# A change to a kernel

A Trainium2 kernel in Tile for eight cores. Each change is traced through the code before it is run; then its result is given, and at the end why.

## The inputs

From the reference program:

~~~python
D_MODEL = 1024
BATCH = 1
SEQ = 256
DEPTH = 2
GRID_W = 64
CTX_LEN = 256
FNET_GROUPS = 4
FNET_CH = 64
D_FNET = FNET_GROUPS * FNET_CH
MLA_HEADS = 6
MLA_Q_RANK = 256
MLA_KV_RANK = 128
MLA_NOPE = 64
MLA_ROPE = 32
MLA_QK = MLA_NOPE + MLA_ROPE
MLA_V = 64
SWA_HEADS = 6
SWA_KV_HEADS = 2
SWA_HEAD_DIM = 64
WINDOW = 128
BLOCK = 128
Q_BLOCK = 128
D_MIX = D_FNET + MLA_HEADS * MLA_V + SWA_HEADS * SWA_HEAD_DIM
IN_SIZES = (D_FNET, MLA_Q_RANK, MLA_KV_RANK, MLA_ROPE,
            SWA_HEADS * SWA_HEAD_DIM, SWA_KV_HEADS * SWA_HEAD_DIM, SWA_KV_HEADS * SWA_HEAD_DIM)
D_IN = sum(IN_SIZES)
IN_SPLITS = tuple(int(v) for v in np.cumsum(IN_SIZES)[:-1])
N_EXPERTS = 16
N_EXPERT_GROUPS = 4
EXPERTS_PER_GROUP = N_EXPERTS // N_EXPERT_GROUPS
TOP_K = 2
D_EXPERT = 512
ROPE_THETA = 10000.0
EPS = 1e-6
kernel_name = "hybrid_dit_fnet_mla_swa_moe"
~~~

The reference program's inputs, by name, type and shape, before any split over the cores:

~~~text
x: bfloat16 [1, 256, 1024]
c: bfloat16 [1, 1024]
ctx: bfloat16 [1, 256, 1024]
c_ctx: bfloat16 [1024]
ada_w: bfloat16 [2, 1024, 6144]
ada_b: bfloat16 [2, 6144]
norm1_g: bfloat16 [2, 1024]
norm2_g: bfloat16 [2, 1024]
w_in: bfloat16 [2, 1024, 1312]
fnet_w: bfloat16 [2, 4, 64, 64]
mla_cq_g: bfloat16 [2, 256]
mla_ckv_g: bfloat16 [2, 128]
mla_w_uq: bfloat16 [2, 256, 576]
mla_w_uk: bfloat16 [2, 128, 384]
mla_w_uv: bfloat16 [2, 128, 384]
mla_q_g: bfloat16 [2, 96]
mla_k_g: bfloat16 [2, 96]
swa_q_g: bfloat16 [2, 64]
swa_k_g: bfloat16 [2, 64]
swa_sink: bfloat16 [2, 6]
w_out: bfloat16 [2, 1024, 1024]
router_w: bfloat16 [1024, 16]
router_b: bfloat16 [16]
exp_w_gate: bfloat16 [2, 16, 1024, 512]
exp_w_up: bfloat16 [2, 16, 1024, 512]
exp_w_down: bfloat16 [2, 16, 512, 1024]
~~~

## The kernel

This version passes the check below. Parts that the changes do not touch are left out, as marked.

~~~python
import numpy as np
import ml_dtypes
import concourse.bass as bass
from concourse import mybir
F32 = mybir.dt.float32
BF = mybir.dt.bfloat16
FH = mybir.dt.float16
AF = mybir.ActivationFunctionType
OP = mybir.AluOpType
AX = mybir.AxisListType
G8 = [list(range(8))]
EPS = 1e-6
# ... lines 13 to 25 left out
CB_ID, CB_ONE, CB_US, CB_M16, CB_IOTA, CB_EB, CB_EC, CB_M32, CB_QK, CB_Q, CB_END = (
    0, 128, 256, 384, 400, 528, 656, 784, 848, 976, 1104)
CF_INVN, CF_INVE, CF_EPS, CF_END = 0, 1, 2, 3
def _consts():
    cb = np.zeros((128, CB_END), np.float64)
    pb = np.zeros((8, 128, 768), np.float64)
    cb[:, CB_ID:CB_ID + 128] = np.eye(128)
    cb[:, CB_ONE:CB_ONE + 128] = 1.0
    cb[:, CB_US:CB_US + 128] = np.triu(np.ones((128, 128)), 1)
# ... lines 35 to 41 stand in the diff
            if j >= 2:
                cb[q, CB_EB + 32 * j + q] = 3e25
            cb[q, CB_EC + 32 * j + q] = 3e25
    i = np.arange(64)
    cc = np.cos(2 * np.pi * np.outer(i, i) / 64) / 8.0
    ss = -np.sin(2 * np.pi * np.outer(i, i) / 64) / 8.0
    for g in range(2):
        pb[:, 64 * g:64 * g + 64, 512 + 64 * g:576 + 64 * g] = cc
        pb[:, 64 * g:64 * g + 64, 640 + 64 * g:704 + 64 * g] = ss
    cb[0, CB_QK:CB_QK + 64] = 0.125
    cb[1, CB_QK + 64:CB_QK + 128] = 1.0
    cb[0, CB_Q:CB_Q + 128] = 0.125
    pf = np.zeros((8, 128, 192), np.float32)
    part = np.arange(128)
    R, p = part // 16, part % 16
    for core in range(8):
        n = 32 * core + np.arange(32)
        for b in range(4):
            m = 32 * R + 16 * (b % 2) + p
# ... lines 61 to 63 left out
        for b in range(2):
            kpos = 32 * R + 16 * b + p
            dist = np.abs(kpos[None, :] - n[:, None])
            pb[core, :32, 256 + 128 * b:256 + 128 * (b + 1)] = np.where(dist <= 128, 0.0, -32768.0)
        def table(d):
# ... lines 69 to 73 left out
            co, si = np.cos(ang), np.sin(ang)
# ... lines 75 to 78 left out
            return co, si * sg
        for d, o in ((32, 0), (64, 64)):
            co, si = table(d)
            for half in range(2):
                r = 64 * half
                pf[core, r:r + 32, o:o + d] = co
                pf[core, r:r + 32, o + d:o + 2 * d] = si
                pf[core, r + 32:r + 64, o:o + d] = 1.0
        pf[core, 0:64, 0:64] *= 8 * 96 ** -0.5
    bf = ml_dtypes.bfloat16
    hd = {1: [None, None, 0, 3], 2: [1, 4, 2, 5]}
    sh = np.zeros((7, 256), np.float64)
    for t in (1, 2):
        for j in range(4):
            h = hd[t][j]
            sh[6 if h is None else h, 128 * (t - 1) + 32 * j:128 * (t - 1) + 32 * j + 32] = 1.0
    return (cb.astype(bf), pb.reshape(1024, 768).astype(np.float16), pf.reshape(1024, 192), sh.astype(bf))
def kernel(tc, ins, outs):
    nc = tc.nc
    V, A, T, P, S = nc.vector, nc.scalar, nc.tensor, nc.gpsimd, nc.sync
# ... lines 99 to 104 left out
    with ExitStack() as es:
        cp = es.enter_context(tc.sbuf_pool(name="const", bufs=1))
        wp = es.enter_context(tc.sbuf_pool(name="wts", bufs=1))
        ap_ = es.enter_context(tc.sbuf_pool(name="act", bufs=1))
        ep = es.enter_context(tc.sbuf_pool(name="exw", bufs=6))
        tp = es.enter_context(tc.sbuf_pool(name="tmp", bufs=1))
        ps1 = es.enter_context(tc.psum_pool(name="ps1", bufs=6))
# ... lines 112 to 114 left out
        def b1(name, dt=F32):
            return ps1.tile([128, 512 if dt == F32 else 1024], dt, name=name, tag="b1")
        def b2(name):
            return ps2.tile([128, 1024], F32, name=name, tag="b2")
# ... lines 119 to 123 left out
        S.dma_start(out=cc_raw[:, 0:1], in_=ins["c"].rearrange("a (p o) -> (a p) o", o=1))
        S.dma_start(out=cc_raw[:, 1:2], in_=ins["c_ctx"].rearrange("(p o) -> p o", o=1))
# ... lines 126 to 128 left out
        cb = cp.tile([128, CB_END], BF, name="cb")
        cf = cp.tile([128, CF_END], F32, name="cf")
        vecs = cp.tile([128, 128], BF, name="vecs")
        vec2 = cp.tile([6, 128], BF, name="vec2")
        A.dma_start(out=xin[0:32, :], in_=ins["x"][0])
        A.dma_start(out=xin[32:64, :], in_=ins["ctx"][0])
        A.dma_start(out=cb[:, 0:256], in_=cb_d[:, 0:256])
# ... lines 136 to 145 left out
        kt = ap_.tile([128, 448], FH, name="kt")
# ... lines 147 to 149 left out
        def cbs(o, n=128, p=128):
            return cb[0:p, o:o + n]
        ident = cbs(CB_ID)
        idh = cp.tile([128, 128], FH, name="idh")
        ones = cbs(CB_ONE)
        win, wout, wuq, wuk, wuv, wg, wu, wd = {}, {}, {}, {}, {}, {}, {}, {}
        inflight = []
        gate = []
        zz = cp.tile([128, 256], FH, name="zz")
        V.memset(zz[:], 0.0)
        def warm(n):
            d = b1("warm_ps")
            for _ in range(n):
                T.matmul(d[:, 0:256], lhsT=zz[:, 0:128], rhs=zz[:], start=True, stop=True)
# ... lines 164 to 172 left out
        def load_win(l):
            win[l] = wp.tile([128, 8, 1312], BF, name="win%d" % l, tag="win")
            for i in range(8):
                wload(win[l][:, i], ins["w_in"][l, 128 * i:128 * i + 128])
        def load_mla(l):
            wuq[l] = wp.tile([128, 2, 576], BF, name="wuq%d" % l, tag="wuq")
            wload(wuq[l][:], ins["mla_w_uq"][l].rearrange("(c p) f -> p c f", p=128))
            wuk[l] = wp.tile([128, 384], BF, name="wuk%d" % l, tag="wuk")
# ... lines 181 to 183 left out
        def load_wout(l):
            wout[l] = wp.tile([128, 8, 1024], BF, name="wout%d" % l, tag="wout")
            src = ins["w_out"][l, 0:640].rearrange("(c p) f -> p c f", p=128)
            for i, n in ((0, 2), (2, 2), (4, 1)):
                wload(wout[l][:, i:i + n], src[:, i:i + n])
            for h in range(2):
                wload(wout[l][64 * h:64 * h + 64, 5:8], ins["w_out"][l, 640 + 192 * h:832 + 192 * h].rearrange("(i p) f -> p i f", p=64))
        EXP = [(0, "exp_w_gate", 8), (0, "exp_w_up", 8), (1, "exp_w_gate", 8), (1, "exp_w_up", 8), (0, "exp_w_down", 4), (1, "exp_w_down", 4)]
        def load_exp(l, which=range(6)):
            for k in which:
                e, nm, n = EXP[k]
                t = {"exp_w_gate": wg, "exp_w_up": wu, "exp_w_down": wd}[nm]
                t[l, e] = ep.tile([128, n, 4096 // n], BF, name="%s%d%d" % (nm, l, e), tag="ew")
                src = ins[nm][l, e].rearrange("(c p) f -> p c f", p=128)
                for i in range(4):
                    wload(t[l, e][:, i * n // 4:(i + 1) * n // 4], src[:, i * n // 4:(i + 1) * n // 4])
        def load_ada(part, l, a, b, tag):
            adaw[part] = wp.tile([128, b - a], BF, name="adaw%d" % part, tag=tag)
            for o in range(0, b - a, 1024):
                wload(adaw[part][:, o:o + 1024], ins["ada_w"][l, :, a + o:a + o + 1024])
        col = {}
        def phase(bufs, n):
            if "ctx" in col:
                col["ctx"].__exit__(None, None, None)
            col["ctx"] = tc.collective(replica_groups=G8, shared_outs=[b_[:] for b_ in bufs], sems=n)
            col["cc"] = col["ctx"].__enter__()
            col["i"] = 0
        def ag(dst, src, pat, mode="repeat"):
            cc = col["cc"]
            recv = cc.sems[col["i"]]
            col["i"] += 1
            inc = cc.remote_dma_broadcast_einops(dst, src, remote_sem=recv, sizes=({"p": 16} if "(R p)" in pat else None), **{mode: pat})
            cc.wait_inc(recv, inc, acquire=[dst])
        def attn_bufs(l):
            UA[l] = ap_.tile([128, 4, 256], FH, name="UA%d" % l, tag="UA")
            VA[l] = ap_.tile([128, 4, 512], FH, name="VA%d" % l, tag="big2")
# ... lines 220 to 223 left out
        UA, VA, KA, ade = {}, {}, {}, {}
# ... lines 225 to 228 left out
        P.dma_start(out=vecs[0:96, :], in_=ins["ada_b"].rearrange("l (r f) -> (l r) f", f=128))
        P.dma_start(out=vecs[96:112, :], in_=ins["norm1_g"].rearrange("l (r f) -> (l r) f", f=128))
        P.dma_start(out=vecs[112:128, :], in_=ins["norm2_g"].rearrange("l (r f) -> (l r) f", f=128))
        P.dma_start(out=vec2[0:4, :], in_=ins["mla_cq_g"].rearrange("l (r f) -> (l r) f", f=128))
        P.dma_start(out=vec2[4:6, :], in_=ins["mla_ckv_g"][:, :])
# ... lines 234 to 237 left out
        pf = cp.tile([128, 192], F32, name="pf")
# ... lines 239 to 256 left out
        V.tensor_tensor(csil[:], ctmp[:], cc_raw[:], op=OP.mult)
# ... lines 258 to 261 left out
        def ada_mm(part, n, lo=0, ps=None):
            if part == 0:
                warm(14)
            if ps is None:
                ps = b1("ada_ps")
            for i in range(lo, n):
                if part == 0 and i == 8:
                    warm(4)
# ... lines 270 to 272 left out
        def ada_send(part, ps, l, v0, nv):
            n = nv * 8
            mine = ap_.tile([128, 2 * n], F32, name="ada_m%d" % part, tag="ada_m")
            cpi = V.tensor_copy(mine[:], ps[:, 0:2 * n])
            if part == 0:
                dep(inflight[2], cpi.ins, "first exchange ahead of the weights")
            ev = ade[part]
            ag(ev[:], mine[:], "R p f -> S p R f")
            return lambda: ada_fin(part, ev, l, v0, nv)
        def ada_fin(part, ev, l, v0, nv):
            n = nv * 8
            dst = mod[:, l, v0:v0 + nv].rearrange("p v c s -> p (v c) s")
            bias = vT[:, 48 * l + 8 * v0:48 * l + 8 * (v0 + nv)].unsqueeze(2).to_broadcast([128, n, 2])
            E = V
            if part == 0:
                V.tensor_reduce(dst.rearrange("p a s -> p (a s)"), ev[:].rearrange("p r f -> p f r"), axis=AX.X, op=OP.add)
            else:
                E = P
                P.tensor_tensor(ev[:, 0:4], ev[:, 0:4], ev[:, 4:8], op=OP.add)
                P.tensor_tensor(ev[:, 0:2], ev[:, 0:2], ev[:, 2:4], op=OP.add)
                P.tensor_tensor(dst.rearrange("p a s -> p (a s)"), ev[:, 0], ev[:, 1], op=OP.add)
            E.tensor_tensor(dst, dst, bias, op=OP.add)
        modA = cp.tile([128, 2, 2, 8, 2], F32, name="modA")
        fin0 = ada(0, 0, 0, 2)
        xT = cp.tile([128, 8, 64], F32, name="xT")
        xps = b1("x_ps", BF)
        for c in range(8):
            T.transpose(xps[:, 64 * c:64 * c + 64], xin[:, 128 * c:128 * c + 128], cb[0:64, 0:64])
        V.tensor_copy(xT[:].rearrange("p c t -> p (c t)"), xps[:, 0:512])
        V.tensor_copy(idh[:], ident)
# ... lines 303 to 307 left out
        T.matmul(pt[:, 128:134], lhsT=vec2[:], rhs=cb[0:6, 0:6], start=True, stop=True)
        warm(5)
        V.tensor_copy(vT[:], pt[:, 0:128])
        V.tensor_copy(v2T[:], pt[:, 128:134])
        def mod_scale(l, which):
            g = vT[:, 96 + 16 * which + 8 * l:96 + 16 * which + 8 * l + 8].unsqueeze(2).to_broadcast([128, 8, 2])
            P.tensor_scalar(modA[:, l, which], mod[:, l, 3 * which + 1], 1.0, None, op0=OP.add)
            P.tensor_tensor(modA[:, l, which], modA[:, l, which], g, op=OP.mult)
        ropeM = cp.tile([128, 2, 2, 32], F32, name="ropeM")
        ropeS = cp.tile([128, 2, 2, 4, 64], F32, name="ropeS")
        gqk = cp.tile([96, 2], F32, name="gqk")
# ... lines 319 to 321 left out
        V.memset(gqk[:], 1.0)
        def gains(l):
            E = P if l else V
            ps = b1("g_ps")
            T.matmul(ps[:, 0:160], lhsT=cb[0:2, CB_QK:CB_QK + 128], rhs=gm[:, l, :], start=True, stop=True)
            T.matmul(ps[:, 160:224], lhsT=cb[0:2, CB_Q:CB_Q + 128], rhs=gm[:, l, 96:160], start=True, stop=True)
            T.matmul(ps[0:96, 224:226], lhsT=gm[:, l, 0:96], rhs=cb[0:2, 0:2], start=True, stop=True)
            gsb = tp.tile([128, 226], F32, name="gsb")
            V.tensor_copy(gsb[:, 0:224], ps[:, 0:224])
# ... lines 331 to 348 stand in the diff
                for k in range(2):
                    T.matmul(p2[:, 128 * (2 * t + k):128 * (2 * t + k) + 128], lhsT=pb[:, 512 + 128 * k:640 + 128 * k], rhs=bd[:, l, t], start=True, stop=True)
            A.activation(bdw[:, l].rearrange("p t k e -> p (t k e)"), p2[:], AF.Copy)
        def sinks():
            p3 = b1("sk_ps")
            for t in range(2):
                T.matmul(p3[:, 2 * t:2 * t + 2], lhsT=shs[:, 128 * t:128 * t + 128], rhs=sk[:], start=True, stop=True)
            V.tensor_copy(sinkc[:].rearrange("p t l -> p (t l)"), p3[:, 0:4])
            V.tensor_scalar(nsink[:], sinkc[:], -1.0, None, op0=OP.mult)
        qzi = {0: 0, 2: 1, 1: 2, 3: 3, 5: 4, 4: 5}
        TH = [[("m", 0), ("m", 1), ("m", 2), ("m", 3)], [("m", 4), ("m", 5), ("s", 0), ("s", 3)], [("s", 1), ("s", 4), ("s", 2), ("s", 5)]]
        def norm_first(dst):
            sq = tp.tile([128, 8, 64], BF, name="sq")
            A.activation(sq[:], xT[:], AF.Square, scale=1.0 / 32)
            xa = tp.tile([128, 8, 64], F32, name="xa", tag="w0")
            V.tensor_tensor(xa[:], xT[:], vT[:, 96:104].unsqueeze(2).to_broadcast([128, 8, 64]), op=OP.mult)
# ... lines 365 to 368 left out
            warm(14)
            A.activation(r[:], ss[:, 0:64], AF.Ln, bias=cf[:, CF_EPS:CF_EPS + 1])
            A.activation(r[:], r[:], AF.Exp, scale=-0.5)
            load_tables()
            V.tensor_tensor(xa[:], xa[:], r[:].unsqueeze(1).to_broadcast([128, 8, 64]), op=OP.mult)
            fin0()
            sc = tp.tile([128, 8, 2], F32, name="sc1")
            V.tensor_scalar(sc[:], mod[:, 0, 1], 1.0, None, op0=OP.add)
            v4 = lambda t: t.rearrange("p c (s t) -> p c s t", s=2)
            for h in range(2):
                bc = lambda m: m[:, 4 * h:4 * h + 4].unsqueeze(3).to_broadcast([128, 4, 2, 32])
                V.tensor_tensor(v4(xa[:, 4 * h:4 * h + 4]), v4(xa[:, 4 * h:4 * h + 4]), bc(sc), op=OP.mult)
                V.tensor_tensor(v4(dst[:, 4 * h:4 * h + 4]), v4(xa[:, 4 * h:4 * h + 4]), bc(mod[:, 0, 0]), op=OP.add)
        def norm_mod(l, which, n, dst, mid=None):
            ns = n // 32
            sq = tp.tile([128, 8, 64], BF, name="sq")
            A.activation(sq[:, :, 0:n], xT[:, :, 0:n], AF.Square, scale=1.0 / 32)
            xa = tp.tile([128, 8, 64], F32, name="xa", tag="w0")
            v4 = lambda t: t[:, :, 0:n].rearrange("p c (s t) -> p c s t", s=ns)
            bc = lambda m: m[:, :, 0:ns].unsqueeze(3).to_broadcast([128, 8, ns, 32])
            V.tensor_tensor(v4(xa), v4(xT), bc(modA[:, l, which]), op=OP.mult)
            ss = b1("ss_ps")
            for c in range(8):
                T.matmul(ss[:, 0:n], lhsT=ones, rhs=sq[:, c, 0:n], start=(c == 0), stop=(c == 7))
            if mid:
                mid()
            r = tp.tile([128, 64], F32, name="rst")
            rh = tp.tile([128, 64], F32, name="rsh")
            A.activation(r[:, 0:n], ss[:, 0:n], AF.Ln, bias=cf[:, CF_EPS:CF_EPS + 1])
# ... lines 398 to 413 stand in the diff
            nq = 32 if last else 64
            W = win[l]
            hT = ap_.tile([128, 8, 64], FH, name="hT", tag="hT")
            if last:
                norm_mod(l, 0, 64, hT, lambda: warm(8))
            else:
                norm_first(hT)
            ckp = b1("ck_ps")
            cqp = b1("cq_ps")
            sps = b1("s_ps")
            ups = b1("u_ps")
# ... lines 425 to 431 stand in the diff
                    A.dma_start(out=pb[:], in_=pb_d[bass.ds(pids[0] * 128, 128), :])
                    A.dma_start(out=cb[:, 256:CB_QK], in_=cb_d[:, 256:CB_QK])
                T.matmul(ckp[:, 0:64], lhsT=W[:, c, CKV0:CKV0 + 128], rhs=hl, start=st, stop=sp)
                for i in range(2):
                    T.matmul(cqp[:, 64 * i:64 * i + 64], lhsT=W[:, c, CQ0 + 128 * i:CQ0 + 128 * i + 128], rhs=hl, start=(st and i == 0), stop=sp, skip_group_check=True)
                qv = W[:, c, QS0:QS0 + 384].rearrange("p (j i d) -> p i j d", j=2, i=3)
                lo = sps[0:64, 0:256].rearrange("p (i j d) -> p i j d", i=2, j=2)
                up = sps[64:128, 0:256].rearrange("p (i j d) -> p i j d", i=2, j=2)
                T.matmul(lo, lhsT=hl, rhs=qv[:, 0:2], start=st, stop=sp)
                T.matmul(up[:, 0], lhsT=hl, rhs=qv[:, 2], start=st, stop=False, skip_group_check=True)
                T.matmul(sps[64:128, 128:256], lhsT=hl, rhs=W[:, c, KS0:KS0 + 128], start=False, stop=sp, skip_group_check=True)
                T.matmul(ups[0:64, 0:256], lhsT=hl, rhs=W[:, c, U0:U0 + 256], start=st, stop=sp)
                T.matmul(ups[64:128, 0:128], lhsT=hl, rhs=W[:, c, VS0:VS0 + 128], start=st, stop=False, skip_group_check=True)
                T.matmul(ups[64:128, 128:160], lhsT=hl, rhs=W[:, c, KR0:KR0 + 32], start=False, stop=sp, skip_group_check=True)
            ckT = tp.tile([128, 64], FH, name="ckT")
            cqT = tp.tile([128, 2, 64], FH, name="cqT")
            csk = tp.tile([128, 64], BF, name="csk")
            csq = tp.tile([128, 2, 64], BF, name="csq")
            A.activation(csq[:].rearrange("p a t -> p (a t)"), cqp[:, 0:128], AF.Square)
            V.tensor_scalar(ckT[:], ckp[:, 0:64], v2T[:, 4 + l:5 + l], None, op0=OP.mult)
            A.activation(csk[:], ckp[:, 0:64], AF.Square)
            for i in range(2):
                V.tensor_scalar(cqT[:, i], cqp[:, 64 * i:64 * i + 64], v2T[:, 2 * l + i:2 * l + i + 1], None, op0=OP.mult)
# ... lines 455 to 513 stand in the diff
                T.transpose(tpm[0][0:96, 128 * h:128 * h + 128], mb[:, h], idh[:])
            for t in range(2):
                T.transpose(tps[:, 128 * t:128 * t + 128], sb[:, 2 * t:2 * t + 2].rearrange("p j d -> p (j d)"), idh[:])
            for h in range(2):
                T.transpose(tpm[1][0:96, 128 * h:128 * h + 128], mb[:, 4 + h], idh[:])
            tv = [tpm[k][0:96, 0:512 - 256 * k].rearrange("p (h r) -> p h r", r=128) for k in range(2)]
# ... lines 520 to 541 stand in the diff
                k, o = (0, o) if o < 256 else (1, o - 256)
                return KA[l][k][0:pr, :, o:o + 64].rearrange("p r (b q) -> p b r q", q=16)[:, b0:b1_]
            def qry(kind, h, t0):
                return qT[:, h, t0:t0 + 32] if kind == "m" else qz[:, qzi[h], t0:t0 + 32]
            mixT = ap_.tile([128, 8, 64], FH, name="mixT", tag="mixT")
            if not last:
                hooks["attn"]()
            fps = b1("ff_ps")
            for s_ in range(1 if last else 2):
# ... lines 551 to 555 left out
            for s_ in range(1 if last else 2):
# ... lines 557 to 562 left out
            groups = (False,) if last else (False, True)
            jobs = [(t, cq) for t in range(3) for cq in groups]
            st = {}
            def scores(k):
                t, cq = jobs[k]
                if cq and t < 2:
                    if "sc" not in st:
                        st["sc"] = b2("scc_ps")
# ... lines 571 to 575 left out
                for j, (kind, h) in enumerate(TH[t]):
                    T.matmul(s[32 * j:32 * j + 32, 0:256 if cq else 512], lhsT=qry(kind, h, 32 if cq else 0), rhs=keys(kind, h, 2 if cq else 0, 4),
                             start=True, stop=(cq or t == 0), skip_group_check=True)
                if t > 0 and cq:
                    T.matmul(s[:, 256:257], lhsT=shs[:, 128 * (t - 1):128 * t], rhs=sk[:, l:l + 1], start=True, stop=True, skip_group_check=True)
                if t > 0 and not cq:
                    T.matmul(s[:, 0:256], lhsT=cbs(CB_EB if t == 1 else CB_EC), rhs=pb[:, 256:512], start=False, stop=True, skip_group_check=True)
                st["s", k] = s
            def smA(k):
# ... lines 585 to 590 left out
                V.tensor_reduce(col(0), s[:, 0:w], axis=AX.X, op=OP.max, negate=True)
# ... lines 592 to 596 left out
                A.activation(pe[:, 0:w], s[:, 0:w], AF.Exp, bias=m, accum_out=col(2))
                if w == n and t > 0:
                    A.activation(col(3), sinkc[:, t - 1, l:l + 1], AF.Exp, bias=m)
                st["p", k] = (pe, col, n, w)
            def smB(k):
                t, cq = jobs[k]
                pe, col, n, w = st["p", k]
                if w == n and t > 0:
                    V.tensor_tensor(col(2), col(2), col(3), op=OP.add)
                V.reciprocal(col(4), col(2))
                dg = tq.tile([128, 128], FH, name="dg")
                V.tensor_scalar(dg[:], idh[:], col(4), None, op0=OP.mult)
# ... lines 609 to 626 left out
            def smV(t):
                pv = b1("pv_ps")
                for pr in range(2):
                    vo = 128 * (2 * t + pr) if 2 * t + pr < 3 else 384
                    for gi, cq in enumerate(groups):
                        bl = range(2) if cq else range(4)
                        for b in bl:
                            T.matmul(pv[:, 128 * pr + 64 * gi:128 * pr + 64 * gi + 64], lhsT=VA[l][:, b + (2 if cq else 0), vo:vo + 128],
# ... lines 635 to 643 left out
            if last:
                warm(8)
# ... lines 646 to 666 left out
            else:
                warm(6)
# ... lines 669 to 693 left out
                smC(5)
                smM(1)
                smV(2)
                smO(1)
                smM(2)
                smO(2)
            nb = 2 if last else 4
            HA = ap_.tile([128, nb, 1024], FH, name="HA%d" % l, tag="HA")
# ... lines 702 to 710 stand in the diff
                phase([HA, GA, RV, ade[2]], 6)
                a2.append(ada_mm(2, 30))
            resid(ov, l, 2, nq)
            C = 64 if last else 128
            h2 = ap_.tile([128, 8, 64], FH, name="h2", tag="hT")
            norm_mod(l, 1, nq, h2, (lambda: warm(8)) if last else (lambda: ada_mm(2, 48, 30, a2[0])))
            lg = b1("lg_ps")
            for c in range(8):
                T.matmul(lg[0:nq, 0:16], lhsT=h2[:, c, 0:nq], rhs=rw[:, c, :], start=(c == 0), stop=(c == 7))
            hps_ = [b1("hp_ps", FH) for _ in range(2)]
            h2r = ap_.tile([64, 1024], FH, name="h2r", tag="h2r")
            rt = tp.tile([64, 16, 16], F32, name="rt")
            col = lambda i, n=16: rt[0:nq, i, 0:n]
            A.activation(col(0), lg[0:nq, 0:16], AF.Exp, scale=-1.0)
            for i in range(2):
                for c in range(4):
                    T.transpose(hps_[i][0:nq, 128 * c:128 * c + 128], h2[:, 4 * i + c, 0:nq], idh[:])
                A.activation(h2r[0:nq, 512 * i:512 * i + 512], hps_[i][0:nq, 0:512], AF.Copy)
            ag(HA[:, 0:2], h2r[0:32, :], "R (b p) f -> S (R p) b f")
            V.tensor_scalar(col(0), col(0), 1.0, None, op0=OP.add)
            V.reciprocal(col(1), col(0))
            V.tensor_tensor(col(2), col(1), rb[0:nq, :], op=OP.add)
# ... lines 733 to 741 left out
            V.tensor_tensor(g4(8), g4(5), g4(6), op=OP.add)
            sel = col(11).rearrange("p (g e) -> p g e", e=4)
            V.tensor_tensor(sel, col(2).rearrange("p (g e) -> p g e", e=4), g4(6).unsqueeze(2).to_broadcast([nq, 4, 4]), op=OP.is_ge)
            V.tensor_reduce(col(9, 1), g4(8), axis=AX.X, op=OP.max)
            V.tensor_tensor(col(12), col(1), col(11), op=OP.mult)
            V.scalar_tensor_tensor(sel, g4(8).unsqueeze(2).to_broadcast([nq, 4, 4]), col(9, 1), col(12).rearrange("p (g e) -> p g e", e=4), op0=OP.is_ge, op1=OP.mult)
            V.tensor_reduce(col(13, 1), col(11), axis=AX.X, op=OP.add)
            V.reciprocal(col(13, 1), col(13, 1))
            gt = ap_.tile([64, 16], F32, name="gt", tag="gt")
            V.tensor_scalar(gt[0:nq, :], col(11), col(13, 1), None, op0=OP.mult)
            ag(GA[:], gt[0:nq, :], "R (b p) (S e) -> S (R p) b e", mode="rearrange")
            if not last:
                ag(HA[:, 2:4], h2r[32:64, :], "R (b p) f -> S (R p) b f")
            if not last:
                f2 = hooks["moe"]()
                gains(1)
                fnet(1)
                f2()
                mod_scale(1, 0)
                mod_scale(1, 1)
                warm(12)
            else:
# ... lines 764 to 770 stand in the diff
            for s_ in range(1, nb):
                T.matmul(rk[:, 2 * s_:2 * nb], lhsT=ones, rhs=mk[:, 0:2 * (nb - s_)], start=False, stop=(s_ == nb - 1), skip_group_check=True)
            V.tensor_copy(gb[:], GA[:])
            rv = tp.tile([128, 8], F32, name="rv")
            V.scalar_tensor_tensor(rv[:, 0:2 * nb], rk[:, 0:2 * nb], 1.0, mk[:], op0=OP.add, op1=OP.mult)
            yt = ap_.tile([128, nb, 1024], FH, name="yt%d" % l, tag="big1")
            def pick(o, n):
                Pm = ap_.tile([128, nb, 2, n], BF, name="Pm", tag="Pm")
                for b in range(nb):
                    for e in range(2):
                        if o:
                            V.tensor_scalar(Pm[:, b, e], cbs(CB_IOTA, n), float(o), rv[:, 2 * b + e:2 * b + e + 1], op0=OP.add, op1=OP.is_equal)
                        else:
                            V.tensor_scalar(Pm[:, b, e], cbs(CB_IOTA, n), rv[:, 2 * b + e:2 * b + e + 1], None, op0=OP.is_equal)
                return Pm
            def gather(Pm, n, first=False):
                hs = ap_.tile([128, 8, 2 * n], FH, name="hs", tag="hs")
                npc = 512 // (2 * n)
                banks = [b1("hs_ps") for _ in range(8 // npc)]
                def part(c2, bs):
                    for b in bs:
                        for k in range(npc):
                            mm = T.matmul(banks[c2][:, 2 * n * k:2 * n * k + 2 * n], lhsT=HA[:, b, 128 * (npc * c2 + k):128 * (npc * c2 + k) + 128], rhs=Pm[:, b].rearrange("p e s -> p (e s)"),
                                     start=(b == 0 and k == 0), stop=(b == nb - 1), skip_group_check=True)
                    return mm
                if nb == 4:
                    for c2 in range(8 // npc):
                        part(c2, (0, 1))
                for c2 in range(8 // npc):
                    mm = part(c2, range(nb)[-2:])
                    if c2 == 0 and first and not last:
                        gate.append(mm.ins)
                        load_exp(0, (4, 5))
# ... lines 804 to 807 left out
                    if c2 % 2:
                        A.activation(dst, hps[:], AF.Copy)
# ... lines 810 to 812 left out
            def sigmoid(gp):
# ... lines 814 to 816 left out
                A.activation(sg[:], gcl[:], AF.Exp, scale=-1.0)
                A.activation(sg[:], sg[:], AF.Ln, bias=1.0)
                sgh = tp.tile([128, 512], FH, name="sgh")
                A.activation(sgh[:], sg[:], AF.Exp, scale=-1.0)
                return gcl, sgh
            def finish(gcl, sgh, up, e=0):
                V.tensor_tensor(gcl[:], gcl[:], up[:], op=OP.mult)
                aT = tp.tile([128, 512], FH, name="aT%d" % e)
                V.tensor_tensor(aT[:], sgh[:], gcl[:], op=OP.mult)
                return aT
            def wide(Pm, hs):
                n = 128
                ysb = ap_.tile([128, 2, 1024], FH, name="ysb", tag="ysb")
                PTm = ap_.tile([128, 2, nb, 128], BF, name="PTm", tag="PTm")
                gsl = tp.tile([128, 2], F32, name="gsl")
                gu = {}
                for e in range(2):
# ... lines 834 to 841 left out
                    if e == 0:
                        gs = b1("gs_ps")
                        pps = b1("pps_ps", BF)
# ... lines 845 to 853 left out
                for e in range(2):
                    for hf in range(2):
# ... lines 856 to 859 left out
                        if last:
                            hw = slice(512 * hf, 512 * hf + 512)
                            V.scalar_tensor_tensor(ysb[:, e, hw], yp[:], gsl[:, e:e + 1], g2b[:, hw], op0=OP.mult, op1=OP.mult)
                        elif hf == 0:
                            V.tensor_scalar(ysb[:, e, 0:512], yp[:], gsl[:, e:e + 1], None, op0=OP.mult)
                        else:
                            A.activation(ysb[:, e, 512:1024], yp[:], AF.Copy, scale=gsl[:, e:e + 1])
                return PTm, ysb
            def narrow(Pm, hs):
                n = 64
                ysb = ap_.tile([128, 2, 1024], FH, name="ysb", tag="ysb")
                PTm = ap_.tile([128, 1, nb, 128], BF, name="PTm", tag="PTm")
# ... lines 872 to 874 left out
                for dst, w in ((gp, wg), (up, wu)):
                    for c in range(8):
                        for e in range(2):
                            T.matmul(dst[64 * e:64 * e + 64, :], lhsT=hs[:, c, n * e:n * e + n], rhs=w[l, e][:, c, :], start=(c == 0), stop=(c == 7), skip_group_check=True)
                gcl, sgh = sigmoid(gp)
                gs = b1("gs_ps")
                pps = b1("pps_ps", BF)
                for b in range(nb):
                    T.matmul(gs[:, 0:2], lhsT=Pm[:, b].rearrange("p e s -> p (e s)"), rhs=gb[:, b], start=(b == 0), stop=(b == nb - 1))
                for b in range(nb):
# ... lines 885 to 887 left out
                V.tensor_copy(PTm[:, 0].rearrange("p b t -> p (b t)"), pps[:, 0:128 * nb])
                ar = finish(gcl, sgh, up)
                atp = b1("at_ps", FH)
                for f in range(4):
                    T.transpose(atp[:, 128 * f:128 * f + 128], ar[:, 128 * f:128 * f + 128], idh[:])
                aT = tp.tile([128, 512], FH, name="aT1")
                V.tensor_copy(aT[:], atp[:, 0:512])
                for hf in range(2):
                    yp = b1("y_ps")
                    for f in range(4):
                        for e in range(2):
                            T.matmul(yp[64 * e:64 * e + 64, :], lhsT=aT[:, 128 * f + 64 * e:128 * f + 64 * e + 64], rhs=wd[l, e][:, f, 512 * hf:512 * hf + 512],
                                     start=(f == 0), stop=(f == 3), skip_group_check=True)
                    hw = slice(512 * hf, 512 * hf + 512)
                    V.scalar_tensor_tensor(ysb[:, 0, hw], yp[:], gsl[:, 0:1], g2b[:, hw], op0=OP.mult, op1=OP.mult)
                return PTm, ysb
            def scatter(PTm, ysb, ne, add):
                for b in range(nb):
                    for hf in range(2):
                        zp = b1("z_ps")
                        for e in range(ne):
                            T.matmul(zp[:], lhsT=PTm[:, e, b], rhs=ysb[:, e, 512 * hf:512 * hf + 512], start=(e == 0), stop=(e == ne - 1))
                        dst = yt[:, b, 512 * hf:512 * hf + 512]
                        if add:
                            V.tensor_tensor(dst, dst, zp[:], op=OP.add)
                        elif hf == 0:
                            V.tensor_copy(dst, zp[:])
                        else:
                            A.activation(dst, zp[:], AF.Copy)
# ... lines 917 to 919 left out
            for s_ in range(nb):
                T.matmul(cn[0:1, 0:2], lhsT=cb[:, CB_ONE:CB_ONE + 1], rhs=mk[:, 2 * s_:2 * s_ + 2], start=(s_ == 0), stop=(s_ == nb - 1))
            cnt = tp.tile([1, 1], mybir.dt.int32, name="cnt")
            V.tensor_reduce(cnt[:], cn[0:1, 0:2], axis=AX.X, op=OP.max)
            PTm, ysb = (narrow if last else wide)(Pm, hs)
            ET = mybir.EngineType
            load = nc.values_load(cnt[0:1, 0:1], engines=[ET.DVE, ET.PE, ET.Activation], min_val=0, max_val=128 * nb)
            scatter(PTm, ysb, 1 if last else 2, False)
            with tc.If(load > C, preferred_fallthrough_block=False):
                for o in range(C, 128 * nb, 128):
                    if o == C:
                        Pm = pick(o, 128)
                        scatter(*wide(Pm, gather(Pm, 128)), 2, True)
                    else:
                        with tc.If(load > o):
                            Pm = pick(o, 128)
                            scatter(*wide(Pm, gather(Pm, 128)), 2, True)
# ... lines 937 to 948 stand in the diff
            for b in range(nb):
                for c in range(8):
                    mm = T.matmul(cv[:, c, 16 * b:16 * b + 16], lhsT=RV[:, b, 128 * c:128 * c + 128], rhs=cbs(CB_M16, 16), start=True, stop=True)
            gate.append(mm.ins)
            load_wout(1)
            load_exp(1, range(4))
            warm(8)
            resid(cv, l, 5, nq)
        def g2_rows():
# ... lines 958 to 974 stand in the diff
            t = tp.tile([128, 8, 64], F32, name="rsd", tag="w0")
            V.tensor_tensor(t[:, :, 0:n].rearrange("p c (s t) -> p c s t", s=ns), psv[:, :, 0:n].rearrange("p c (s t) -> p c s t", s=ns),
                            mod[:, l, v, :, 0:ns].unsqueeze(3).to_broadcast([128, 8, ns, 32]), op=OP.mult)
            V.tensor_tensor(xT[:, :, 0:n], xT[:, :, 0:n], t[:, :, 0:n], op=OP.add)
        def at_attn():
            fin = ada(1, 0, 2, 4)
            fnet(0)
            P.dma_start(out=rw[:], in_=ins["router_w"].rearrange("(c p) e -> p c e", p=128))
            P.dma_start(out=rb[:], in_=ins["router_b"].rearrange("(o e) -> o e", o=1).broadcast_to([64, 16]))
            fin()
            mod_scale(0, 1)
        def at_moe():
            return ada_send(2, a2[0], 1, 0, 6)
        hooks = {"attn": at_attn, "moe": at_moe}
        OAs, a2, outp = [], [], []
        load_mla(0)
        load_ada(1, 0, 2048, 6144, "adaB")
        layer(0, False)
# ... lines 993 to 1004 stand in the diff
~~~

## The check

Each version is built for the chip and then run in the instruction-level simulator with its race detector on. The run must end, and the outputs must be finite and agree with the reference within bounds. A version can fail by a data race, a semaphore race, a deadlock, NaN or inf, wrong values, a read of memory that it has not written, or a refusal by the build. The simulator fills memory that was never written with NaN and refuses most reads of bytes that still belong to an earlier tile. Tile gives a tile its slot at its first write; tiles of one tag take their slots in the order in which the code first writes them, while other ready work may be reordered; a deadlock over slots is found when the kernel is built.

## Change 1, to the kernel above

~~~diff
--- before.py
+++ after.py
@@ -35,7 +35,8 @@
     for p in range(128):
         cb[p, CB_M16 + p % 16] = 1.0
         for b in range(2):
-            cb[p, CB_M32 + 48 * b + p % 16] = 1.0
+            t = 16 * b + p % 16
+            cb[p, CB_M32 + 32 * b + 16 * (t % 2) + t // 2] = 1.0
     cb[:, CB_IOTA:CB_IOTA + 128] = np.arange(1, 129)[None]
     for j in range(4):
         for q in range(32):
@@ -331,18 +332,16 @@
             V.tensor_copy(gsb[0:64, 224:226], ps[0:64, 224:226])
             V.tensor_tensor(gqk[0:64, l:l + 1], gsb[0:64, 224:225], gsb[0:64, 225:226], op=OP.mult)
             V.tensor_scalar(gqk[0:64, l:l + 1], gqk[0:64, l:l + 1], 96 ** -0.5, None, op0=OP.mult)
-            def tab(dst_c, dst_s, g, co, si, d):
-                q = d // 4
-                E.tensor_tensor(dst_c, g, co, op=OP.mult)
-                gv = g.rearrange("p (a h n) -> p a h n", a=2, h=2)
-                sv = si.rearrange("p (a h n) -> p a h n", a=2, h=2)
-                dv = dst_s.rearrange("p (a h n) -> p a h n", a=2, h=2)
+            def tab(dst_c, dst_s, g, co, si, j, d):
+                bc = lambda t: t.unsqueeze(1).to_broadcast([128, j, d])
+                E.tensor_tensor(dst_c, bc(g), bc(co), op=OP.mult)
                 for h in range(2):
-                    E.tensor_tensor(dv[:, :, h], gv[:, :, 1 - h], sv[:, :, h], op=OP.mult)
-            tab(ropeM[:, l, 0], ropeM[:, l, 1], gsb[:, 64:96], pf[:, 0:32], pf[:, 32:64], 32)
-            for j in range(4):
-                g = gsb[:, 160:224] if j < 2 else gsb[:, 96:160]
-                tab(ropeS[:, l, 0, j], ropeS[:, l, 1, j], g, pf[:, 64:128], pf[:, 128:192], 64)
+                    v = lambda t, k: t.rearrange("p (a h n) -> p a h n", a=2, h=2)[:, :, k].unsqueeze(1).to_broadcast([128, j, 2, d // 4])
+                    E.tensor_tensor(dst_s.rearrange("p j (a h n) -> p j a h n", a=2, h=2)[:, :, :, h], v(g, 1 - h), v(si, h), op=OP.mult)
+            tab(ropeM[:, l, 0:1], ropeM[:, l, 1:2], gsb[:, 64:96], pf[:, 0:32], pf[:, 32:64], 1, 32)
+            for j in range(2):
+                g = gsb[:, 96:160] if j else gsb[:, 160:224]
+                tab(ropeS[:, l, 0, 2 * j:2 * j + 2], ropeS[:, l, 1, 2 * j:2 * j + 2], g, pf[:, 64:128], pf[:, 128:192], 2, 64)
         def fnet(l):
             p2 = b1("f_ps")
             for t in range(2):
@@ -398,16 +397,15 @@
             A.activation(rh[:, 0:n], r[:, 0:n], AF.Exp, scale=-0.5)
             V.tensor_tensor(xa[:, :, 0:n], xa[:, :, 0:n], rh[:, 0:n].unsqueeze(1).to_broadcast([128, 8, n]), op=OP.mult)
             V.tensor_tensor(v4(dst), v4(xa), bc(mod[:, l, 3 * which]), op=OP.add)
-        def rope(E, x, tabc, tabs, j, d, nm):
+        def rope(E, x, tabc, tabs, j, d, nm, mid=None):
             t1 = tp.tile([128, j, d], F32, name=nm + "1")
             t2 = tp.tile([128, j, d], F32, name=nm + "2")
-            q = d // 4
-            vw = (lambda t: t) if len(x.shape) == 3 else (lambda t: t.rearrange("p (k h) d -> p k h d", k=2))
-            E.tensor_tensor(vw(t1[:]), x, vw(tabc), op=OP.mult)
+            v = lambda t, k: t.rearrange("p j (a h n) -> p j a h n", a=2, h=2)[:, :, :, k]
+            E.tensor_tensor(t1[:], x, tabc, op=OP.mult)
+            if mid:
+                mid()
             for h in range(2):
-                for a in range(2):
-                    o, i = (2 * a + h) * q, (2 * a + 1 - h) * q
-                    E.tensor_tensor(vw(t2[:])[..., o:o + q], x[..., i:i + q], vw(tabs)[..., o:o + q], op=OP.mult)
+                E.tensor_tensor(v(t2[:], h), v(x, 1 - h), v(tabs, h), op=OP.mult)
             E.tensor_tensor(t1[:], t1[:], t2[:], op=OP.add)
             return t1
         def layer(l, last):
@@ -425,7 +423,7 @@
             for c in range(8):
                 st, sp = (c == 0), (c == 7)
                 hl = hT[:, c, :]
-                if c == 1 and not last:
+                if c == 3 and not last:
                     gains(0)
                 if c == 4 and not last:
                     sinks()
@@ -455,59 +453,57 @@
             stp = b1("st_ps")
             mps = b2("m_ps")
             vps = b1("v_ps")
-            mv = mps[:].rearrange("p (k f) -> p k f", k=2)[:, :, 0:288].rearrange("p k (h d) -> p k h d", d=96)
+            mv = mps[:].rearrange("p (h d) -> p h d", d=128)[:, 0:6, 0:96]
             one = cb[:, CB_ONE:CB_ONE + 1]
             T.matmul(stp[64:128, 0:1], lhsT=csk[:], rhs=one, start=True, stop=True)
             T.matmul(stp[0:64, 0:1], lhsT=csq[:, 0], rhs=one, start=True, stop=False)
             T.matmul(stp[0:64, 0:1], lhsT=csq[:, 1], rhs=one, start=False, stop=True)
             for k in range(2):
-                T.matmul(mps[0:64, 512 * k:512 * k + 288], lhsT=cqT[:, 0], rhs=wuq[l][:, 0, 288 * k:288 * k + 288], start=True, stop=False)
-                T.matmul(mv[64:128, k, :, 0:64], lhsT=ckT[:], rhs=wuk[l][:, 192 * k:192 * k + 192].rearrange("p (h d) -> p h d", d=64), start=True, stop=True)
-                T.matmul(mps[0:64, 512 * k:512 * k + 288], lhsT=cqT[:, 1], rhs=wuq[l][:, 1, 288 * k:288 * k + 288], start=False, stop=True)
+                hd = slice(4 * k, 4 * k + 4 - 2 * k)
+                wq = lambda i: wuq[l][:, i].rearrange("p (h d) -> p h d", d=96)[:, hd]
+                T.matmul(mv[0:64, hd], lhsT=cqT[:, 0], rhs=wq(0), start=True, stop=False)
+                T.matmul(mv[64:128, hd, 0:64], lhsT=ckT[:], rhs=wuk[l][:].rearrange("p (h d) -> p h d", d=64)[:, hd], start=True, stop=True)
+                T.matmul(mv[0:64, hd], lhsT=cqT[:, 1], rhs=wq(1), start=False, stop=True)
             T.matmul(vps[64:128, 0:384], lhsT=ckT[:], rhs=wuv[l][:], start=True, stop=True)
             warm(14)
-            sv = tp.tile([128, 4, 64], F32, name="sv")
-            A.activation(sv[:].rearrange("p j d -> p (j d)"), sps[:, 0:256], AF.Copy)
+            sqs = tp.tile([128, 256], F32, name="sqs")
+            A.activation(sqs[:], sps[:, 0:256], AF.Square, scale=0.125)
+            rs = tp.tile([128, 4], F32, name="rs")
+            V.tensor_reduce(rs[:], sqs[:].rearrange("p (j d) -> p j d", d=64), axis=AX.X, op=OP.add)
             st4 = tp.tile([128, 4], F32, name="st4")
             A.activation(st4[:, 0:1], stp[:, 0:1], AF.Ln, scale=cf[:, CF_INVN:CF_INVN + 1], bias=cf[:, CF_EPS:CF_EPS + 1])
             A.activation(st4[:, 1:2], st4[:, 0:1], AF.Exp, scale=0.5)
+            sv = tp.tile([128, 4, 64], F32, name="sv")
+            A.activation(sv[:].rearrange("p j d -> p (j d)"), sps[:, 0:256], AF.Copy)
+            sr = rope(P, sv[:], ropeS[:, l, 0], ropeS[:, l, 1], 4, 64, "rs")
             ut = ap_.tile([64, 256], FH, name="ut", tag="ut")
             A.activation(ut[:], ups[0:64, 0:256], AF.Copy)
             ag(UA[l][:], ut[:], "R (b p) f -> S (R p) b f")
-            sr = rope(P, sv[:], ropeS[:, l, 0], ropeS[:, l, 1], 4, 64, "rs")
             if not last:
                 for h in range(2):
                     P.dma_start(out=bd[64 * h:64 * h + 64, :, :, 64 * h:64 * h + 64].rearrange("c l t e -> c (l t) e"),
                                 in_=ins["fnet_w"].rearrange("l (t h) c e -> h c (l t) e", h=2)[h])
-            sqs = tp.tile([128, 256], F32, name="sqs")
-            A.activation(sqs[:], sps[:, 0:256], AF.Square, scale=0.125)
-            V.tensor_scalar(mv[64:128, :, :, 64:96], ups[64:128, 128:160].unsqueeze(1).unsqueeze(1).to_broadcast([64, 2, 3, 32]),
-                            st4[64:128, 1:2], None, op0=OP.mult)
+            V.tensor_scalar(st4[:, 3:4], stp[:, 0:1], cf[:, CF_INVE:CF_INVE + 1], EPS * EPS, op0=OP.mult, op1=OP.add)
+            V.tensor_scalar(mv[64:128, :, 64:96], ups[64:128, 128:160].unsqueeze(1).to_broadcast([64, 6, 32]), st4[64:128, 1:2], None, op0=OP.mult)
             sqm = tp.tile([128, 6, 96], F32, name="sqm", tag="w0")
             for k in range(2):
-                A.activation(sqm[:, 3 * k:3 * k + 3], mv[:, k], AF.Square, scale=96 ** -0.5)
-            A.activation(st4[:, 2:3], st4[:, 0:1], AF.Exp, scale=-0.5)
-            V.tensor_scalar(st4[:, 3:4], stp[:, 0:1], cf[:, CF_INVE:CF_INVE + 1], EPS * EPS, op0=OP.mult, op1=OP.add)
-            vt = ap_.tile([128, 512], FH, name="vt", tag="vt")
-            A.activation(vt[64:128, 384:512], ups[64:128, 0:128], AF.Copy)
-            A.activation(vt[64:128, 0:384], vps[64:128, 0:384], AF.Copy, scale=st4[64:128, 2:3])
-            ag(VA[l][:], vt[64:128, :], "R (b p) f -> S (R p) b f")
-            rs = tp.tile([128, 4], F32, name="rs")
-            V.tensor_reduce(rs[:], sqs[:].rearrange("p (j d) -> p j d", d=64), axis=AX.X, op=OP.add)
+                A.activation(sqm[:, 4 * k:4 * k + 4 - 2 * k], mv[:, 4 * k:4 * k + 4 - 2 * k], AF.Square, scale=96 ** -0.5)
+                if k == 0:
+                    A.activation(rs[:], rs[:], AF.Ln, bias=cf[:, CF_EPS:CF_EPS + 1])
+                    A.activation(rs[:], rs[:], AF.Exp, scale=-0.5)
             rr = tp.tile([128, 6], F32, name="rr")
-            for k in range(2):
-                V.tensor_reduce(rr[:, 3 * k:3 * k + 3], sqm[:, 3 * k:3 * k + 3], axis=AX.X, op=OP.add)
-            A.activation(rs[:], rs[:], AF.Ln, bias=cf[:, CF_EPS:CF_EPS + 1])
-            A.activation(rs[:], rs[:], AF.Exp, scale=-0.5)
+            def squares():
+                for k in range(2):
+                    V.tensor_reduce(rr[:, 4 * k:4 * k + 4 - 2 * k], sqm[:, 4 * k:4 * k + 4 - 2 * k], axis=AX.X, op=OP.add)
+            mr = rope(V, mv[:, :, 64:96], ropeM[:, l, 0].unsqueeze(1).to_broadcast([128, 6, 32]), ropeM[:, l, 1].unsqueeze(1).to_broadcast([128, 6, 32]), 6, 32, "rm", squares)
             A.activation(rr[:], rr[:], AF.Ln, bias=st4[:, 3:4])
             A.activation(rr[:], rr[:], AF.Exp, scale=-0.5)
-            mr = rope(V, mv[:, :, :, 64:96], ropeM[:, l, 0].unsqueeze(1).to_broadcast([128, 6, 32]), ropeM[:, l, 1].unsqueeze(1).to_broadcast([128, 6, 32]), 6, 32, "rm")
+            mb = tp.tile([128, 6, 96], FH, name="mb")
+            for h in range(6):
+                A.activation(mb[:, h, 0:64], mv[:, h, 0:64], AF.Copy, scale=rr[:, h:h + 1])
+            V.tensor_tensor(mb[:, :, 64:96], mr[:], rr[:].unsqueeze(2).to_broadcast([128, 6, 32]), op=OP.mult)
             sb = tp.tile([128, 4, 64], FH, name="sb")
             V.tensor_tensor(sb[:], sr[:], rs[:].unsqueeze(2).to_broadcast([128, 4, 64]), op=OP.mult)
-            mb = tp.tile([128, 6, 96], FH, name="mb")
-            V.tensor_tensor(mb[:].rearrange("p (k h) d -> p k h d", k=2)[:, :, :, 0:64], mv[:, :, :, 0:64],
-                            rr[:].rearrange("p (k h) -> p k h", k=2).unsqueeze(3).to_broadcast([128, 2, 3, 64]), op=OP.mult)
-            V.tensor_tensor(mb[:, :, 64:96], mr[:], rr[:].unsqueeze(2).to_broadcast([128, 6, 32]), op=OP.mult)
             tpm = [b1("tm_ps", FH) for _ in range(2)]
             tps = b1("t_ps", FH)
             for h in range(4):
@@ -520,22 +516,27 @@
             V.tensor_scalar(kt[0:96, 0:256].rearrange("p (h t) -> p h t", t=64), tv[0][:, :, 64:128], gqk[:, l:l + 1], None, op0=OP.mult)
             ag(KA[l][0][:], kt[:, 0:256], "R p f -> S p R f")
             A.activation(kt[:, 384:448], tps[:, 192:256], AF.Copy)
-            ki = V.tensor_scalar(kt[0:96, 256:384].rearrange("p (h t) -> p h t", t=64), tv[1][:, :, 64:128], gqk[:, l:l + 1], None, op0=OP.mult)
+            V.tensor_scalar(kt[0:96, 256:384].rearrange("p (h t) -> p h t", t=64), tv[1][:, :, 64:128], gqk[:, l:l + 1], None, op0=OP.mult)
             ag(KA[l][1][:], kt[:, 256:448], "R p f -> S p R f")
-            if not last:
-                gate.append(ki.ins)
-                load_wout(0)
-                load_ada(2, 1, 0, 2048, "adaA")
-                load_ada(3, 1, 2048, 6144, "adaB")
-                load_exp(0, range(4))
-            else:
-                gate.append(ki.ins)
-                load_exp(1, (4, 5))
             qT = ap_.tile([96, 6, 64], FH, name="qT", tag="qT")
             V.tensor_copy(qz[0:64, 0:3].rearrange("p j t -> p (j t)"), tps[0:64, 0:192])
             V.tensor_copy(qz[64:128, 3:6].rearrange("p j t -> p (j t)"), tps[64:128, 0:192])
             A.activation(qT[:, 0:4], tv[0][:, :, 0:64], AF.Copy)
             A.activation(qT[:, 4:6], tv[1][:, :, 0:64], AF.Copy)
+            vt = ap_.tile([128, 512], FH, name="vt", tag="vt")
+            A.activation(st4[:, 2:3], st4[:, 0:1], AF.Exp, scale=-0.5)
+            A.activation(vt[64:128, 0:384], vps[64:128, 0:384], AF.Copy, scale=st4[64:128, 2:3])
+            vi = A.activation(vt[64:128, 384:512], ups[64:128, 0:128], AF.Copy)
+            ag(VA[l][:], vt[64:128, :], "R (b p) f -> S (R p) b f")
+            if not last:
+                gate.append(vi.ins)
+                load_wout(0)
+                load_ada(2, 1, 0, 2048, "adaA")
+                load_ada(3, 1, 2048, 6144, "adaB")
+                load_exp(0, range(2))
+            else:
+                gate.append(vi.ins)
+                load_exp(1, (4, 5))
             def keys(kind, h, b0, b1_):
                 o = h * 64 if kind == "m" else 384
                 pr = 96 if kind == "m" else 128
@@ -702,9 +703,9 @@
             GA = ap_.tile([128, nb, 2], F32, name="GA%d" % l, tag="GA")
             RV = ap_.tile([128, nb, 1024], FH, name="RV%d" % l, tag="big2")
             if last:
-                OA = wp.tile([128, 2, 1024], BF, name="OA", tag="win")
-                OAs.append(OA)
-                phase([HA, GA, RV, OA], 5)
+                OA = wp.tile([128, 2, 2, 512], BF, name="OA", tag="win")
+                OAs.extend(OA[:, h] for h in range(2))
+                phase([HA, GA, RV, *OAs], 5)
                 warm(8)
             else:
                 ada_buf(2, 48)
@@ -764,7 +765,10 @@
                 g2b = g2_rows()
                 warm(8)
             mk = tp.tile([128, nb * 2], BF, name="mk%d" % l, tag="mk")
-            V.tensor_scalar(mk[:], GA[:].rearrange("p b e -> p (b e)"), 0.0, None, op0=OP.is_gt)
+            mi = V.tensor_scalar(mk[:], GA[:].rearrange("p b e -> p (b e)"), 0.0, None, op0=OP.is_gt)
+            if not last:
+                gate.append(mi.ins)
+                load_exp(0, (2, 3))
             gb = tp.tile([128, nb, 2], FH, name="gb%d" % l, tag="gb")
             rk = b1("rk_ps")
             T.matmul(rk[:, 0:2 * nb], lhsT=cbs(CB_US), rhs=mk[:], start=True, stop=False, skip_group_check=True)
@@ -937,12 +941,12 @@
             ag(RV[:, 0:2], yt[:, 0:2], "R (S p) b f -> S (R p) b f", mode="rearrange")
             if not last:
                 ag(RV[:, 2:4], yt[:, 2:4], "R (S p) b f -> S (R p) b f", mode="rearrange")
+            warm(16)
             if last:
-                op_ = outp[0]
                 for hf in range(2):
                     hw = slice(512 * hf, 512 * hf + 512)
                     for b in range(nb):
-                        T.matmul(op_[0:32, hw], lhsT=cbs(CB_M32 + 32 * b, 32), rhs=RV[:, b, hw], start=False, stop=(b == nb - 1), skip_group_check=True)
+                        T.matmul(outp[hf][0:32, :], lhsT=cbs(CB_M32 + 32 * b, 32), rhs=RV[:, b, hw], start=False, stop=(b == nb - 1), skip_group_check=True)
                 return
             cps2 = b1("cmb_ps")
             cv = cps2[:].rearrange("p (c t) -> p c t", c=8)
@@ -958,17 +962,16 @@
             gh = tp.tile([128, 8], FH, name="gh")
             V.tensor_copy(gh[:], mod[:, 1, 5, :, 0])
             xh = tp.tile([128, 8, 32], FH, name="xh")
-            V.tensor_copy(xh[:], xT[:, :, 0:32])
+            V.tensor_copy(xh[:].rearrange("p c (b a) -> p c b a", b=2), xT[:, :, 0:32].rearrange("p c (a b) -> p c b a", b=2))
             g2b = tp.tile([128, 1024], F32, name="g2b")
-            op_ = b2("out_ps")
-            outp.append(op_)
+            outp.extend(b1("out_ps") for _ in range(2))
             for hf in range(2):
                 gp = b1("g2_ps")
                 for c in range(4):
                     T.matmul(gp[:, 128 * c:128 * c + 128], lhsT=gh[:, 4 * hf + c:4 * hf + c + 1].to_broadcast([128, 128]), rhs=idh[:], start=True, stop=True)
                 A.activation(g2b[:, 512 * hf:512 * hf + 512], gp[:], AF.Copy)
             for c in range(8):
-                T.matmul(op_[0:32, 128 * c:128 * c + 128], lhsT=xh[:, c], rhs=idh[:], start=(c % 4 == 0), stop=False, skip_group_check=True)
+                T.matmul(outp[c // 4][0:32, 128 * (c % 4):128 * (c % 4) + 128], lhsT=xh[:, c], rhs=idh[:], start=(c % 4 == 0), stop=False, skip_group_check=True)
             return g2b
         def resid(psv, l, v, n):
             ns = n // 32
@@ -993,12 +996,13 @@
         attn_bufs(1)
         phase([UA[1], VA[1], *KA[1]], 4)
         layer(1, True)
-        op_ = outp[0]
-        xo = ap_.tile([32, 1024], BF, name="xo")
-        V.tensor_copy(xo[:, 0:512], op_[0:32, 0:512])
-        A.activation(xo[:, 512:1024], op_[0:32, 512:1024], AF.Copy)
-        OA = OAs[0]
-        ag(OA[:], xo[:], "R (b p) f -> S (R p) b f")
+        xo = ap_.tile([32, 2, 512], BF, name="xo")
+        for h in range(2):
+            if h == 0:
+                V.tensor_copy(xo[:, 0], outp[0][0:32, :])
+            else:
+                A.activation(xo[:, 1], outp[1][0:32, :], AF.Copy)
+            ag(OAs[h][:], xo[:, h], "R (b p) f -> S (R p) b f")
         col["ctx"].__exit__(None, None, None)
-        for b in range(2):
-            S.dma_start(out=outs[0][0].rearrange("(r b p) f -> b r p f", r=8, b=2)[b], in_=OA[:, b, :])
+        for h in range(2):
+            (S if h == 0 else A).dma_start(out=outs[0][0].rearrange("(q b) f -> q b f", b=2)[:, :, 512 * h:512 * h + 512], in_=OAs[h][:])
~~~

### Trace

1. Hunks in order.
 - `CB_M32`: columns of the 32-wide combine matrix permuted.
 - `gains`: `tab` builds `ropeM`, `ropeS` with broadcast operands.
 - `rope`: `v` views and a `mid` hook.
 - `c == 1` becomes `c == 3`.
 - Middle of `layer`: `mv` gets a pitch of 128 per head in `mps`; `sqs`, `rs`, `st4`, `rr`, `mb` are reordered; `vt` and the `VA` exchange move last.
 - Loads: gate `vi`, `load_exp(0, range(2))` now and `(2, 3)` after `mk`.
 - Last phase: `OA` is `[128, 2, 2, 512]`, two shared outs.
 - `warm(16)` added; `outp` becomes two `b1` tiles; `xh` permuted; the output leaves in two halves on S and A.

2. Output permutation. `xh` viewed as `(b a)` takes `xT` viewed as `(a b)`, so row 16b+a holds token 2a+b. That puts token t at 16*(t%2)+t//2. The mask writes `32 * b + 16 * (t % 2) + t // 2` with t = 16b+p%16. For p=0, b=0: column 0. For p=5, b=0: t=5, column 16+2=18, and `xh` has token 5 at b=1, a=2, row 18. For p=15, b=1: t=31, 32+16+15=63, address 847, below `CB_QK` 848. The load `cb[:, 256:CB_QK]` covers it. Both addends of a row are the same token.

3. Output write. `"R (b p) f -> S (R p) b f"` with p=16 sends row 16b+p of core R to partition 16R+p, slot b: token 32R+2p+b = 2(16R+p)+b. The store uses `"(q b) f -> q b f"` with q=16R+p. It matches. Columns are 512h to 512h+512, disjoint between the S and A DMAs.

4. Semaphores of the last phase. Were five enough? Exchanges with `last`: `HA[:, 0:2]`, `GA`, `RV[:, 0:2]`, then two for `OAs`. That is five, indices 0 to 4, for `phase(..., 5)`. The printed code used only four of five before, so the spare one is taken. `b_[:]` on the views `OA[:, h]` is an ordinary slice, and `OAs` is filled before `phase` reads it. `OA` stays 4096 bytes in tag `win`.

5. Attention phase. Order of `ag` becomes UA, KA0, KA1, VA, four exchanges for `phase(..., 4)`. Each takes `cc.sems[col["i"]]` in program order, identical on every core, and each wait acquires its own `dst`. No index is shared.

6. `tab`. For `ropeM`, j=1, d=32: output `[128, 1, 32]`, second output `[128, 1, 2, 8]`, operands broadcast to `[128, 1, 2, 8]`. For `ropeS`, j=0 fills heads 0 and 1 with `gsb[:, 160:224]`, j=1 fills 2 and 3 with `96:160`; the removed loop made the same choice. Three free dims, the rank of `bc(sc)` in `norm_first`. All operands are SBUF, so P is legal for l=1.

7. `rope`. h=0: t2 halves 0 of each a come from x halves 1 times `tabs` halves 0; the removed offsets `(2a+h)q` and `(2a+1-h)q` agree. In the V call only `x` is in PSUM, so the one-PSUM-input limit of the Trainium skill's PSUM page holds. In the P call `sv` is SBUF, as GpSimd needs.

8. `mps` layout. Head h starts at column 128h. k=0: `hd` = 0:4, columns 0 to 479, first bank. k=1: `4*1+4-2` = 6, heads 4 and 5, columns 512 to 735, second bank. Does any matmul cross a bank? No. Widths are 384 and 192. Queries write partitions 0–63 and keys 64–127. The key matmul's `start=True` falls between the two query matmuls; per the PSUM page it clears only the quadrants it writes, so the query bits survive.

9. Is every read element of `mv` written? Partitions 0–63 have all 96 columns. Partitions 64–127 have 0:64 from `wuk` and 64:96 from `V.tensor_scalar(mv[64:128, :, 64:96], ...)`, fp32, ahead of both Squares. The gap 96:128 is never read, since `mv` is cut at `0:96`. `sqm` gets heads 0:4 and 4:6, and `squares()` reduces the same slices before `A.activation(rr[:], ...)`.

10. Statistics. `st4[:, 0:1]` precedes columns 1 and 2; column 3 is written before `bias=st4[:, 3:4]`; column 2 before `scale=st4[64:128, 2:3]`. `rs` is reduced before its Ln, and Exp before `sb`. `mb[:, h, 0:64]` by A and `64:96` by V fill all of it before the transposes. `vt[64:128]` is filled 0:384 and 384:512 before its `ag`. A and V both read `mps`; Tile serializes same-bank pairs.

11. `b1` slots, six. `vps` and `ups` now live past `tpm`, `tps`. At `tps`: `ups`, `vps`, `tpm` twice, `tps` is five, and `stp` at most a sixth. `stp` frees after column 3, `sps` after `sv`; neither reader needs a later tile. The late `vt` copies need only `vps`, `ups`, `st4`. No cycle. `gains(0)` at c=3 still allocates after the four tiles of c=0 and before `sinks()` at c=4.

12. `outp` pins two of six from `g2_rows` on. First writes there are `g2_ps` twice, then `outp[0]` at c=0, `outp[1]` at c=4. With four left: `narrow` holds `gp`, `up`, `gs`, `pps`, exactly four; then `at_ps` can take `gp`'s slot after the sigmoid. `gather` with n=64 uses two banks, with n=128 four. `wide` writes `gp`, `up`, `gs`, `pps`, then the second expert's pair. Can that jam? Part of that body is left out. The visible roles let `gp` go through `gcl`, independent of the second pair. `warm(16)` needs one slot with no reader.

13. Accumulation in `outp`. `start=(c % 4 == 0)` clears each tile's bank once; c=1..3 overwrite where bits are clear; the final matmuls use `start=False` on `[0:32, :]`, where all bits are set. Each tile owns its bank, so V on `outp[0]` and A on `outp[1]` cannot collide.

14. Loads. `ew` order stays 0,1,2,3,4,5 for l=0, then l=1. `wg[0, 1]` and `wu[0, 1]` are set after `mk`, before `wide` reads them. `mi` depends on `GA`, which needs none of those weights. `wload` is left out, so how it reads `gate` is not shown.

15. Weighing. No fault was found. The riskiest access is the pair of pinned `outp` banks against the expert tiles; `gp`, `up`, `gs`, `pps` fitting the remaining four closes it for the main path. The next is two shared outs inside one tile, disjoint by `OA[:, h]`. The forecast is a pass, with remaining doubt on the left-out body of `wide` and on `wload`.

Verdict before the run: it passes the check (chance of passing: 85 in 100).

### Result

The version deadlocked.

~~~text
concourse.bass_interp.DeadlockException: Deadlock detected!
Tile hs_ps_3029 (needed by I-3022, BassTileConditionalBlock from kernel.py::932) is waiting for a slot of tag 'b1' of pool 'ps1' (bufs=6); only 2 of that tag's slots are held (by out_ps_2843, out_ps_2844), but this control-flow block can't start until as many are free as its body uses.
If the tiles on a line above must be live at the same time, raise bufs= for their tag or give some of them another tag.
Core 0, ins I-3498, InstRemoteDMABroadcastHostgenTriggerAnt from kernel.py::216 deadlocked waiting for instruction I-3259, InstTensorTensor from kernel.py::916 to complete in instruction I-3498
Core 0, ins I-3498, InstRemoteDMABroadcastHostgenTriggerAnt from kernel.py::216 deadlocked waiting for instruction I-3485, InstTensorTensor from kernel.py::916 to complete in instruction I-3498
Core 0, ins I-3499, InstRemoteWaitInc from kernel.py::217 deadlocked waiting for instruction I-349
~~~

## Trying a fix

The message says that the block at line 932, `with tc.If(load > C, ...)`, cannot start: its body needs more free slots of tag `b1` than remain while `out_ps_2843` and `out_ps_2844` hold two of six. `outp.extend(b1("out_ps") for _ in range(2))` set it off. Both tiles are first written in `g2_rows`, before the block, and last used after it, by the final matmuls and the `xo` copies. The body names over six `b1` tiles: `gather(Pm, 128)` alone takes 8 // 2 = 4 banks, then `wide` and `scatter` take more. The slots are reserved before the block, so reuse inside it, on which step 12 relied, does not lower that need. The message's last line is cut. A repair can keep `outp` out of `b1`; tag `b2` carried it before and offers two banks.

~~~diff
--- before.py
+++ after.py
@@ -965,5 +965,6 @@
             V.tensor_copy(xh[:].rearrange("p c (b a) -> p c b a", b=2), xT[:, :, 0:32].rearrange("p c (a b) -> p c b a", b=2))
             g2b = tp.tile([128, 1024], F32, name="g2b")
-            outp.extend(b1("out_ps") for _ in range(2))
+            op_ = b2("out_ps")
+            outp.extend(op_[:, 512 * h:512 * h + 512] for h in range(2))
             for hf in range(2):
                 gp = b1("g2_ps")
~~~

The block finds all six `b1` slots free again, as in the passing version. Each half of the `b2` tile is one 2 KiB bank, so the `start` flags and the two halves' reads stay bank by bank. The last layer's `m_ps` is read out long before `g2_rows`, so `b2` is free. What remains is a fault that the deadlock hid, above all in the split final exchange into two views of `OA`, or in the reordered loads; both looked sound in the printed lines. Chance of passing: 84 in 100.

The patched version passed the check.

The run confirms that the accumulators in `b1` were the fault; it tested the hunks only together and was not run on a chip. The patch cures the fault for the check and gives up only separate tiles for the two halves. No other printed place needs mending.

## Why change 1 failed

Tile schedules an `If` as one discrete unit, and the block can't start until as many slots of the tag are free as its body uses. A tile first written before the block, not used in it, and last used after it by work that needs what the block writes lowers the slots on offer for the whole wait; it cannot be released first, because its last use has to come after the block. Before the change, `op_ = b2("out_ps")` kept the accumulators in another pool, so nothing of tag `b1` was held across the block.

On a chip. The build stops while the instructions are being ordered, so no program exists and nothing reaches a chip.

The trace in hindsight. Step 12 went wrong. It saw that "`outp` pins two of six", then tested the remaining four as if the conditional code took slots one by one: "`gather` with n=64 uses two banks, with n=128 four". It never quoted `with tc.If(load > C, preferred_fallthrough_block=False):`, although in the last layer a gather with n=128 occurs only under it, and `narrow`, not `wide`, serves that layer's main path. The printed diff showed `op_ = b2("out_ps")` being removed, which should have raised the question of slots held across that block.

Step 4's "the spare one is taken" holds: four exchanges were printed for `phase([HA, GA, RV, OA], 5)`, and the fifth is the second half of the output. Step 15 called the main path closed and left its doubt on the left-out body of `wide` and on `wload`; the `tc.If`, the six slots of `b1` and the two held tiles were printed; that the need exceeds four is what the message shows. Step 13's bits and banks hold in the patched version too, where each half of the one tile is a bank of its own.

To carry over. When a change moves a long-lived tile into a shared slot tag, look for a `tc.If` between its first write and its last use. If there is one whose body does not use the tile, compare the slots that such tiles leave free with the number of tiles of that tag that the body names, or with all the tag's slots if it names more, since reuse inside the body does not lower that need and the block waits for all of those before it starts.
